# A change to a kernel

A Trainium2 kernel in Tile. Each change is traced through the code before it is run; then its result is given, and at the end why.

## The inputs

From the reference program:

~~~python
D_MODEL = 2048
BATCH = 1
SEQ = 256
DEPTH = 2
DEC_BATCH = 8
DEC_SEQ = 1
PAST_LEN = 1024
PAGE_SIZE = 128
MIX_WIDTH = D_MODEL
N_MEM = 256
MEM_HEADS = 4
MEM_HD = 128
MEM_Q_DIM = MEM_HEADS * MEM_HD
WINDOW = 128
SWA_HD = 64
SWA_Q_HEADS = (MIX_WIDTH - MEM_Q_DIM) // SWA_HD
SWA_KV_HEADS = 4
SWA_GROUP = SWA_Q_HEADS // SWA_KV_HEADS
SWA_Q_DIM = SWA_Q_HEADS * SWA_HD
SWA_KV_DIM = SWA_KV_HEADS * SWA_HD
N_BUCKETS = 32
MAX_DISTANCE = WINDOW
HG_DK = 128
HG_DV = 128
HG_HEADS = (MIX_WIDTH - MEM_Q_DIM) // HG_DV
HG_K_DIM = HG_HEADS * HG_DK
HG_V_DIM = HG_HEADS * HG_DV
HG_CHUNK = 64
N_SWA_LAYERS = (DEPTH + 1) // 2
N_HG_LAYERS = DEPTH // 2
SWA_SPLITS = (SWA_Q_DIM, SWA_KV_DIM, SWA_KV_DIM, MEM_Q_DIM, MIX_WIDTH)
HG_SPLITS = (HG_K_DIM, HG_K_DIM, HG_V_DIM, MEM_Q_DIM, MIX_WIDTH)
DEEPNORM_ALPHA = (2.0 * DEPTH) ** 0.25
DEEPNORM_BETA = (8.0 * DEPTH) ** -0.25
LN_EPS = 1e-5
RMS_EPS = 1e-6
kernel_name = 'swa_sink_hgrn2_memxattn_hybrid_step'
def setup_inputs(seed: int = 0) -> dict:
    key = jax.random.key(seed)
    ks = jax.random.split(key, 20)
    def nrm(k, shape, scale=1.0):
        return jax.random.normal(k, shape, jnp.float32) * scale
    win_buf = min(WINDOW, PAST_LEN)
    d_in = D_MODEL ** -0.5
    return {
        'x_prompt': nrm(ks[0], (BATCH, SEQ, D_MODEL)),
        'x_sample': nrm(ks[1], (DEC_BATCH, DEC_SEQ, D_MODEL)),
        'cache_mem_k': nrm(ks[2], (DEPTH, DEC_BATCH, N_MEM, MEM_HEADS, MEM_HD)),
        'cache_mem_v': nrm(ks[3], (DEPTH, DEC_BATCH, N_MEM, MEM_HEADS, MEM_HD)),
        'cache_swa_k': nrm(ks[4], (N_SWA_LAYERS, DEC_BATCH, win_buf, SWA_KV_HEADS, SWA_HD)),
        'cache_swa_v': nrm(ks[5], (N_SWA_LAYERS, DEC_BATCH, win_buf, SWA_KV_HEADS, SWA_HD)),
        'state_hgrn': nrm(ks[6], (N_HG_LAYERS, DEC_BATCH, HG_HEADS, HG_DK, HG_DV), 0.5),
        'mem_prompt': nrm(ks[7], (BATCH, N_MEM, D_MODEL)),
        'rel_bias': nrm(ks[8], (N_BUCKETS, SWA_Q_HEADS), 0.5),
        'swa_w_in': nrm(ks[9], (N_SWA_LAYERS, D_MODEL, sum(SWA_SPLITS)), d_in),
        'swa_sinks': nrm(ks[10], (N_SWA_LAYERS, SWA_Q_HEADS), 0.5),
        'hg_w_in': nrm(ks[11], (N_HG_LAYERS, D_MODEL, sum(HG_SPLITS)), d_in),
        'hg_lb_logits': nrm(ks[12], (DEPTH, HG_K_DIM)),
        'hg_norm_w': 1.0 + nrm(ks[13], (N_HG_LAYERS, HG_V_DIM), 0.02),
        'w_mem_k': nrm(ks[14], (DEPTH, D_MODEL, MEM_Q_DIM), d_in),
        'w_mem_v': nrm(ks[15], (DEPTH, D_MODEL, MEM_Q_DIM), d_in),
        'w_out': nrm(ks[16], (DEPTH, MIX_WIDTH, D_MODEL), DEEPNORM_BETA * MIX_WIDTH ** -0.5),
        'ln_w': 1.0 + nrm(ks[17], (DEPTH, D_MODEL), 0.02),
        'ln_b': nrm(ks[18], (DEPTH, D_MODEL), 0.02),
    }
def setup_inputs(seed=0):
    import zlib
    import numpy as np
    out = dict(_drawn_inputs(seed))
    spreads = {}
    factors = {'cache_mem_k': 4.951,
     'cache_mem_v': 3.771,
     'rel_bias': 3.549,
     'swa_sinks': 8.0,
     'hg_norm_w': 8.0}
    for name, (base, spread) in spreads.items():
        noise = np.random.default_rng([zlib.crc32(name.encode()), seed]).standard_normal(out[name].shape)
        drawn = base * np.exp(spread * noise) if base else spread * noise
        out[name] = jnp.asarray(drawn.astype(out[name].dtype))
    for name, factor in factors.items():
        out[name] = (out[name] * factor).astype(out[name].dtype)
    return out
~~~

## The kernel

This version passes the check below. Parts that the changes do not touch are left out, as marked.

~~~python
import math
from collections import deque
from contextlib import ExitStack, nullcontext
import numpy as np
import concourse.bass as bass
import concourse.tile as tile
from concourse import mybir
from concourse._compat import with_exitstack
F32 = mybir.dt.float32
F16 = mybir.dt.float16
I32 = mybir.dt.int32
AF = mybir.ActivationFunctionType
ALU = mybir.AluOpType
AX = mybir.AxisListType
P = 128
NC = 16
TP = 256
TS = 8
T = TP + TS
NQ = 12
WARM = 7
TA = 176
TB = T - TA
NSPLIT = 8
GR = 4
LROW = P * 287 + 32
NM = 4
HD = 12
NG1 = 8
LATER = tuple(range(6, HD))
SW = 1024.0
SA = 8.0
SP = 1024.0
SK = 2048.0
CP = 1.0 / (SW * SA)
CSWA = 0.125 / (SA * SA)
CMEM = (128.0 ** -0.5) / (SA * SA)
MASKED = -1.0e30
ALPHA = 4.0 ** 0.25
LN_EPS = 1e-5
RMS_EPS = 1e-6
HALVES = ((0, slice(0, 64), slice(64, P)), (1, slice(64, P), slice(0, 64)))
LEVELS = (1, 2, 4, 8, 16, 32, 64)
KEPT = P // 2 + 2 * TS
NMASK = (len(LEVELS) - 1) * 64
SM_LB = 0
SM_NORM = SM_LB + 2 * HD
SM_LNW = SM_NORM + HD
SM_LNB = SM_LNW + 2 * NC
SM_SINK = SM_LNB + 2 * NC
SM_N = SM_SINK + 26
class Stream:
    def __init__(self, nc, pool, nraw, nsplit):
        self.nc, self.pool = nc, pool
        self.nraw, self.nsplit = nraw, nsplit
        self.units = []
        self.raw = {}
        self.hl = {}
    def add(self, src, fn, scale=SW, pre=None, split=True, whole=False, home=None):
        self.units.append((src, fn, scale, pre, split, split and not whole, home))
    def parts(self, i):
        n = 4 if i == 0 else 2 if i < 4 else 1
        src = self.units[i][0]
        if isinstance(src, list):
            return [None]
        w = src.shape[1] // n
        return [slice(k * w, (k + 1) * w) for k in range(n)]
    def load(self, i):
        t = self.pool.tile([P, 2048], F32, tag="raw", name=f"raw{i}", bufs=self.nraw)
        for k, s in enumerate(self.parts(i)):
            if s is None:
                for home, src in self.units[i][0]:
                    self.nc.sync.dma_start(home(t), src)
                continue
            self.nc.sync.dma_start(t[:, s], self.units[i][0][:, s])
            if i < 4:
                self.after_load(i, k)
        self.raw[i] = t
    def prep(self, i):
        _, _, scale, _, split, _, home = self.units[i]
        raw = self.raw[i]
        if not split:
            self.hl[i] = raw
            return
        if home:
            hl = home(i)
        else:
            hl = self.pool.tile([P, 2, 2048], F16, tag="hl", name=f"hl{i}", bufs=self.nsplit)
        for k, s in enumerate(self.parts(i)):
            if i < 4:
                self.before_split(i, k)
# ... lines 92 to 98 left out
    def run(self, pump):
        n = len(self.units)
        loaded = prepped = 0
        free = 0
        def loads():
            nonlocal loaded
            while loaded < n and loaded < free + self.nraw:
                self.load(loaded)
                loaded += 1
        loads()
        for i in range(n):
            while prepped < min(loaded, i + self.nsplit):
                self.prep(prepped)
                if self.units[prepped][5] and free == prepped:
                    free += 1
                prepped += 1
                loads()
            self.units[i][1](self.hl.pop(i))
            del self.raw[i]
            while free < prepped and (free <= i or self.units[free][5]):
                free += 1
            loads()
            pump(i)
            if prepped < n and self.units[prepped][3] is not None:
                self.units[prepped][3](self.raw[prepped])
@with_exitstack
def trunk_kernel(
# ... lines 126 to 130 left out
    w_in0: bass.AP,
    w_in1: bass.AP,
    w_mk: bass.AP,
    w_mv: bass.AP,
    w_o: bass.AP,
    c_mk: bass.AP,
    c_mv: bass.AP,
    c_sk: bass.AP,
    c_sv: bass.AP,
    state: bass.AP,
    small: bass.AP,
    relb: bass.AP,
# ... lines 143 to 156 left out
):
    nc = tc.nc
    mm = nc.tensor.matmul
    cp = ctx.enter_context(tc.tile_pool(name="cp", bufs=1))
    ps = ctx.enter_context(tc.tile_pool(name="ps", bufs=1, space=bass.MemoryType.PSUM))
    dp = ctx.enter_context(tc.tile_pool(name="dp", bufs=1, space=bass.MemoryType.DRAM))
    def bank(tag, bufs, name):
        return ps.tile([P, 512], F32, tag=tag, name=name, bufs=bufs)
    stream = Stream(nc, cp, 4, 4)
    xres = cp.tile([P, NC, T], F32, name="xres")
    small_t = cp.tile([P, SM_N], F32, name="small_t")
    nc.gpsimd.dma_start(small_t, small)
    ident = cp.tile([P, P], F32, name="ident")
    nc.gpsimd.dma_start(ident, ident_d)
    ident16 = cp.tile([P, P], F16, name="ident16")
    l0 = ExitStack()
    pm = l0.enter_context(tc.tile_pool(name="pm", bufs=1))
    rel_t = pm.tile([33, 24], F32, name="rel_t")
    nc.gpsimd.memset(rel_t[32:33], MASKED)
    nc.gpsimd.dma_start(rel_t[0:32], relb)
    oneh_t = cp.tile([33, 383 + P], F32, tag="ms", name="oneh_t", bufs=2)
    nc.scalar.dma_start(oneh_t, onehot_d)
    sinks_t = small_t[: TS * NQ, SM_SINK + 24 :]
    ones_ln = cp.tile([P, P], F32, name="ones_ln")
    nc.vector.memset(ones_ln, 1.0 / 2048.0)
    nones = cp.tile([P, P], F32, name="nones")
    nc.gpsimd.memset(nones, -1.0 / P)
    ones_rms = cp.tile([P, P], F32, name="ones_rms")
    nc.vector.memset(ones_rms, 1.0 / 128.0)
    eps_rms = cp.tile([P, 1], F32, name="eps_rms")
    nc.vector.memset(eps_rms, RMS_EPS)
    nsink = pm.tile([P, 24], F32, name="nsink")
    nsinks = pm.tile([TS * NQ, 2], F32, name="nsinks")
    lb = cp.tile([P, HD], F32, name="lb")
    hl_lb = cp.tile([P, 4, HD], F32, name="hl_lb")
    lbw = cp.tile([P, 4, HD], F32, name="lbw")
    l_t = cp.tile([24, 383], F32, tag="ms", name="l_t", bufs=2)
    l_d = dp.tile([24, LROW], F32, name="l_d")[:, :]
    bias_s = pm.tile([P, 2, NQ], F32, name="bias_s")
    kept = {pi: dp.tile([P, 2, KEPT], F32, name=f"kept{pi}") for pi in sorted({h // 2 for h in LATER})}
    def small_work():
        with ExitStack() as behind:
            for first in (*stream.settled, first_mm[0]):
                behind.enter_context(tc.issue_after(first.ins))
            small_ops()
    def small_ops():
        nc.vector.tensor_copy(ident16, ident)
        nc.vector.tensor_scalar_mul(nsink, small_t[:, SM_SINK : SM_SINK + 24], -1.0)
        nc.vector.tensor_scalar_mul(nsinks, sinks_t, -1.0)
        lg = small_t[:, SM_LB : SM_LB + 2 * HD].rearrange("p (l h) -> p l h", l=2)
        nc.vector.tensor_tensor(lbw[:, 0], lg[:, 0], lg[:, 1], op=ALU.max)
        for l in range(2):
# ... lines 209 to 226 left out
    def split_all(items, scale):
        for hi, _, src in items:
            nc.scalar.activation(hi, src, AF.Copy, scale=scale)
        for hi, lo, src in items:
            nc.vector.scalar_tensor_tensor(lo, src, scale, hi, op0=ALU.mult, op1=ALU.subtract)
    def split_from(dst_hi, dst_lo, src, scale):
        split_all([(dst_hi, dst_lo, src)], scale)
    xhl = cp.tile([P, 2, NC, T], F16, name="xhl")
    mhl = pm.tile([P, 2, NC, TP], F16, name="mhl")
    mix = cp.tile([P, NC, T], F32, name="mix")
    bhl = mix.bitcast(F16).rearrange("p c (s t) -> p s c t", s=2)
    mqhl = cp.tile([P, 2, NM, T], F16, name="mqhl")
    mkhl = cp.tile([P, 2, NM, TP], F16, name="mkhl")
    mvhl = cp.tile([P, 2, 2, 512], F16, name="mvhl")
    def x_part(i, k):
        return slice(k, k + 1) if i == 0 else slice(4 * i + 2 * k, 4 * i + 2 * k + 2)
    def load_x(i, k):
        c = x_part(i, k)
        nc.sync.dma_start(xres[:, c], xT[:, c])
    def split_x(i, k):
        c = x_part(i, k)
        split_from(xhl[:, 0, c], xhl[:, 1, c], xres[:, c], SA)
    stream.after_load, stream.before_split = load_x, split_x
    warm = cp.tile([P, 512], F16, tag="ms", name="warm", bufs=2)
    nc.vector.memset(warm, 0.0)
    for i in range(WARM):
        heat = mm(bank("pv", 1, f"warm{i}"), warm[:, :P], warm, start=True, stop=True)
    side = deque()
    def pump(n):
        for _ in range(n):
            while side:
                try:
                    next(side[0])
                    break
                except StopIteration:
                    side.popleft()
            if not side:
                return
    def drain():
        while side:
            for _ in side.popleft():
                pass
    first_mm = []
    def passes(out, lhs, rhs, start, stop):
        mm(out, lhs(0), rhs(0), start=start, stop=False)
        mm(out, lhs(0), rhs(1), start=False, stop=False)
        return mm(out, lhs(1), rhs(0), start=False, stop=stop)
    def proj(hl, src, n, name, cols=slice(None), tag="pj"):
        w = hl.rearrange("p s (c f) -> p s c f", c=NC)
        pt = bank(tag, 2, name)
        for c in range(NC):
            passes(pt[:, :n], lambda s: w[:, s, c], lambda s: src[:, s, c, cols], c == 0, c == NC - 1)
        return pt[:, :n]
    p0 = l0.enter_context(tc.tile_pool(name="p0", bufs=1))
    qst = p0.tile([P, NQ, 2, TP], F16, name="qst")
    qss = p0.tile([P, 2, NQ, TS], F16, name="qss")
    kf = p0.tile([P, 2, T], F32, name="kf")
    kst = p0.tile([P, 2, 2, 2, TP], F16, name="kst")
    vf = p0.tile([P, 2, T], F32, name="vf")
    vhl = p0.tile([P, 2, 2, 256], F16, name="vhl")
    vsn = p0.tile([TS, 256], F32, name="vsn")
    tbias = {}
    def spread_bias(g):
        dst = bass.AP(tensor=l_d.tensor, offset=l_d.offset + g * 32 * 287, ap=[[LROW, 24], [288, 32], [1, 287]])
        src = l_t[:, 96 - 32 * g : 383 - 32 * g].unsqueeze(1).to_broadcast([24, 32, 287])
        nc.gpsimd.dma_start(dst, src)
    def load_bias(j):
        if j < NQ and j not in tbias:
            t = p0.tile([P, 2, 256], F32, tag="tb", name=f"tb{j}", bufs=2)
            src = bass.AP(tensor=l_d.tensor, offset=l_d.offset + 2 * j * LROW + 31, ap=[[287, P], [LROW, 2], [1, 256]])
            nc.sync.dma_start(t, src)
            tbias[j] = t
# ... lines 299 to 321 left out
    def k_done(p, pt):
        nc.scalar.activation(kf[:, p], pt, AF.Copy, scale=CP)
        split_all([(kst[own, 0, p, a], kst[own, 1, p, a], pt[own, :TP]) for a, own, _ in HALVES], 1.0 / SW)
        for a, own, other in HALVES:
            nc.vector.tensor_copy(kst[other, :, p, a], kst[own, :, p, a])
        if p == 1:
            nc.gpsimd.dma_start(kp_o, kf[:, :, P:TP])
    def v_done(p, pt):
        nc.scalar.activation(vf[:, p], pt, AF.Copy, scale=CP)
        if p == 1:
            nc.gpsimd.dma_start(vp_o, vf[:, :, P:TP])
    def v_rows(p):
        f = slice(p * P, (p + 1) * P)
        pt = bank("pt", 2, f"vt{p}")
        for n in range(2):
            nc.tensor.transpose(pt[:, n * P : (n + 1) * P], vf[:, p, n * P : (n + 1) * P], ident)
        nc.tensor.transpose(pt[:TS, 256:384], vf[:, p, TP:T], ident)
        src = pt[:, :256].rearrange("p (n f) -> p n f", n=2)
        split_from(vhl[:, 0, :, f], vhl[:, 1, :, f], src, SA)
        nc.vector.tensor_copy(vsn[:, f], pt[:TS, 256:384])
    def q_unit(j):
        def fn(hl):
            load_bias(j)
            load_bias(j + 1)
            pt = proj(hl, xhl, T, f"q{j}")
            halves = [(qst[own, j, a], qst[other, j, a], pt[own, :TP]) for a, own, other in HALVES]
            split_all(halves + [(qss[:, 0, j], qss[:, 1, j], pt[:, TP:T])], 1.0 / SW)
            side.append(swa_side(j))
        return fn
    def swa_side(j):
        pr = j // 6
        tb = tbias.pop(j)
        s = p0.tile([P, 2, 384], F32, tag="s", name=f"s{j}", bufs=2)
        nm = p0.tile([P, 2, 2], F32, tag="nm", name=f"nm{j}", bufs=2)
        z = p0.tile([P, 2, 2], F32, tag="z", name=f"z{j}", bufs=2)
        es = p0.tile([P, 2, 2], F32, tag="es", name=f"es{j}", bufs=2)
# ... lines 358 to 393 left out
        for a in range(2):
            phl[a] = p0.tile([P, 2, 384], F16, tag="phl", name=f"phl{j}_{a}", bufs=2)
# ... lines 396 to 412 left out
        o = p0.tile([P, 2, 2, 64], F32, tag="ob", name=f"ob{j}", bufs=1)
        nc.vector.tensor_tensor(o, pov, z.rearrange("p a n -> p n a").unsqueeze(3).to_broadcast([P, 2, 2, 64]), op=ALU.mult)
        def turn():
            for n in range(2):
                nc.tensor.transpose(po[:, TP + n * P : TP + (n + 1) * P], o[:, n].rearrange("p a d -> p (a d)"), ident)
            nc.scalar.activation(mix[:, j, :TP], po[:, TP:], AF.Copy, scale=1.0 / (SA * SP))
            done[0].add(j)
# ... lines 420 to 424 left out
    def finish():
        while turns:
            turns.pop()()
    pss = {}
    def sk_pre(raw):
        v = raw.rearrange("p (r b k) -> p r b k", r=2, b=TS)
        nc.vector.tensor_copy(v[:, :, :, 0], kf[:, :, TP:T])
        nc.gpsimd.dma_start(ks_o, raw)
    def sk_unit(hl):
# ... lines 434 to 447 left out
        st = p0.tile([P, 2, TS, NQ], F32, name="st_s")
# ... lines 449 to 455 left out
        R = TS * NQ
# ... lines 457 to 459 left out
        rows = p0.tile([R, 2, P], F32, tag="s", name="rows_sb", bufs=2)
        nm = p0.tile([R, 2], F32, name="nm_s")
        z = p0.tile([R, 2], F32, name="z_s")
        es = p0.tile([R, 2], F32, name="es_s")
# ... lines 464 to 477 left out
        phl = p0.tile([P, 2, 2, R], F16, name="phl_s")
# ... lines 479 to 481 left out
    def sv_pre(raw):
        v = raw.rearrange("p (b f) -> p b f", b=TS)
        for b in range(TS):
            nc.gpsimd.dma_start(v[0:1, b], vsn[b : b + 1])
        nc.gpsimd.dma_start(vs_o, raw)
    def sv_unit(hl):
# ... lines 488 to 505 left out
        done[0].add("swa")
    def mq_unit(h):
        def fn(hl):
            pt = proj(hl, xhl, T, f"mq{h}")
            split_from(mqhl[:, 0, h], mqhl[:, 1, h], pt, 1.0 / SW)
        return fn
    def mk_unit(l, h):
        def fn(hl):
            pt = proj(hl, mhl, TP, f"mk{l}{h}")
            f = cp.tile([P, TP], F32, tag="ms", name=f"mkf{l}{h}", bufs=2)
            nc.scalar.activation(f, pt, AF.Copy, scale=CP)
            nc.gpsimd.dma_start(mk_o[l, :, h], f)
            split_from(mkhl[:, 0, h], mkhl[:, 1, h], pt, 1.0 / SW)
        return fn
    mvp = {}
    def mv_unit(l, t):
        def fn(hl):
# ... lines 523 to 533 left out
            if t == 3:
                for m in range(2):
                    f = cp.tile([P, 512], F32, tag="ms", name=f"mvf{l}{m}", bufs=2)
# ... lines 537 to 540 left out
    def memp_side(l, h):
        sc = bank("sc", 2, f"msc{l}{h}")
        s = cp.tile([P, 2, TP], F32, tag="ms", name=f"ms{l}{h}", bufs=2)
        nm = cp.tile([P, 2], F32, tag="mnm", name=f"mnm{l}{h}", bufs=2)
        z = cp.tile([P, 2], F32, tag="mz", name=f"mz{l}{h}", bufs=2)
        scv = sc.rearrange("p (n m) -> p n m", n=2)
        for n in range(2):
            passes(scv[:, n], lambda i: mqhl[:, i, h, n * P : (n + 1) * P], lambda i: mkhl[:, i, h], True, True)
        nc.vector.tensor_reduce(nm, scv, axis=AX.X, op=ALU.max, negate=True)
        nc.vector.tensor_scalar_mul(nm, nm, CMEM)
        for n in range(2):
            nc.scalar.activation(s[:, n], scv[:, n], AF.Exp, bias=nm[:, n : n + 1], scale=CMEM, accum_out=z[:, n : n + 1])
        nc.vector.reciprocal(z, z)
        for n in range(2):
            nc.vector.tensor_scalar_mul(s[:, n], s[:, n], z[:, n : n + 1])
        yield
        pt = bank("pt", 2, f"mpt{l}{h}")
        for m in range(2):
            for n in range(2):
                nc.tensor.transpose(pt[:, m * 256 + n * P : m * 256 + (n + 1) * P], s[:, n, m * P : (m + 1) * P], ident)
        phl = cp.tile([P, 2, 512], F16, tag="mphl", name=f"mphl{l}{h}", bufs=2)
        split_from(phl[:, 0], phl[:, 1], pt, SP)
        po = bank("pv", 1, f"mpo{l}{h}")
        for m in range(2):
            passes(
                po[:, :TP],
                lambda i: mvhl[:, i, m, h * P : (h + 1) * P],
                lambda i: phl[:, i, m * 256 : (m + 1) * 256],
                m == 0,
                m == 1,
            )
        nc.scalar.activation(mix[:, NQ + h, :TP], po[:, :TP], AF.Copy, scale=1.0 / (SA * SP))
        done[l].add(NQ + h)
        yield
    mst = {}
    def ck_unit(l, t):
        def fn(hl):
            v = hl.rearrange("p s (b h m) -> p s b h m", b=2, h=NM)
# ... lines 579 to 592 left out
    def mems_soft(l):
        R = TS * NM
        sv = mst["s"][:, :128].rearrange("p (r s) -> p r s", s=2)
        st = cp.tile([P, 2 * R], F32, tag="mst", name=f"mst{l}")
# ... lines 597 to 600 left out
        rows = cp.tile([R, TP], F32, tag="mrows", name=f"mrows{l}")
        nm = cp.tile([R, 1], F32, tag="mrnm", name=f"mrnm{l}")
        z = cp.tile([R, 1], F32, tag="mrz", name=f"mrz{l}")
# ... lines 604 to 611 left out
        phl = cp.tile([P, 2 * R, 2], F16, tag="msphl", name=f"msphl{l}")
        split_from(phl[:, :, 0], phl[:, :, 1], pb[:, : 2 * R], SP)
        mst["p"] = phl
    def cv_unit(l, t):
        def fn(hl):
            v = hl.rearrange("p s (b m f) -> p s b m f", b=2, m=2)
            R = TS * NM
# ... lines 619 to 630 left out
            if t == 3:
                so = cp.tile([P, NM, TS], F32, tag="mso", name=f"msos{l}")
# ... lines 633 to 636 left out
    def gate_unit(l, j):
        def fn(hl):
            pt = proj(hl, xhl, T, f"g{l}{j}")
            a = cp.tile([P, T], F32, tag="sil", name=f"sil{l}{j}", bufs=3)
            silu2(a, pt)
            fin[l].append((a, j))
            if len(fin[l]) >= 3:
                gate_fin(l)
        return fn
    fin = {0: deque(), 1: deque()}
    done = {0: set(), 1: set()}
    def gate_fin(l):
        a, j = fin[l].popleft()
        while j not in done[l]:
            pump(1)
        assert (("swa" if l == 0 else j) if j < NQ else "mem") in done[l]
        gate_by(a, mix[:, j], j)
    def gate_by(a, b, j):
        nc.vector.scalar_tensor_tensor(a, a, 0.5 * CP * SA, b, op0=ALU.mult, op1=ALU.mult)
        nc.scalar.activation(bhl[:, 0, j], a, AF.Copy)
        nc.vector.tensor_tensor(bhl[:, 1, j], a, bhl[:, 0, j], op=ALU.subtract)
    def silu2(out, pt):
        nc.scalar.activation(out, pt, AF.Tanh, scale=0.5 * CP)
        nc.vector.scalar_tensor_tensor(out, out, 1.0, pt, op0=ALU.add, op1=ALU.mult)
    acc, steps = {}, {}
    room = xhl.bitcast(F32).rearrange("p s c t -> p (s c t)")
    def out_part(l, i, hl, cols, tag="pj", first=False):
        n = len(range(*cols.indices(T)))
        pt = proj(hl, bhl, n, f"o{l}{i}_{cols.start}", cols, tag)
        with tc.high_priority(400) if first else nullcontext():
            residual(l, i, cols, n, pt)
    def residual(l, i, cols, n, pt):
# ... lines 669 to 679 left out
        else:
            sq = cp.tile([P, T], F32, tag="sq", name=f"sq{l}{i}_{cols.start}", bufs=2)
# ... lines 682 to 688 left out
    def out_unit(l, i):
        def fn(hl):
            if i == 0:
                drain()
                while fin[l]:
                    gate_fin(l)
                for s in range(2):
                    acc[s] = cp.tile([P, T], F32, tag="mphl", name=f"acc{l}{s}", bufs=2)
            if l == 0 or i < NC - NSPLIT:
                out_part(l, i, hl, slice(0, T))
            else:
                held[i] = hl
                out_part(l, i, hl, slice(0, TA))
            if i == NC - 1:
                if l == 0:
                    side.append(layer_norm())
                else:
                    finish_tokens()
        return fn
    held = {}
    H2 = {}
    def hold(i):
        if "p" not in H2:
            l1.close()
            H2["p"] = l2.enter_context(tc.tile_pool(name="p2", bufs=1))
        return H2["p"].tile([P, 2, 2048], F16, tag="held", name=f"held{i}", bufs=NSPLIT)
# ... lines 715 to 736 left out
    def ln_scalars(l, i):
        k = l * NC + i
        return (small_t[:, o + k : o + k + 1] for o in (SM_LNW, SM_LNB))
    def layer_norm():
        def homes(k):
            tags = ("mean", "sil", 3), ("rstd", "sil", 3), ("r0", "sq", 2)
            return [cp.tile([P, T], F32, tag=tag, name=f"{n}{k}", bufs=bufs) for n, tag, bufs in tags]
# ... lines 744 to 756 left out
        def homes(n, at):
            return lambda k: [room[:, at + j * n : at + (j + 1) * n] for j in range(3)]
        def spread(t, n):
            return t.unsqueeze(1).to_broadcast([P, GR, n])
        def group(g):
            return slice(g * GR, (g + 1) * GR)
        first, rest = slice(0, TA), slice(TA, T)
        mean, rstd = norm_factors(1, first, homes(TA, NC * TB))
        def first_group(g, summed, squared):
            z = xres[:, group(g), first]
            nc.vector.tensor_tensor(z, z, spread(mean, TA), op=ALU.subtract)
            with tc.issue_after(summed.ins):
                nc.vector.tensor_tensor(z, z, spread(rstd, TA), op=ALU.mult)
            with tc.issue_after(squared.ins):
                for i in range(g * GR, (g + 1) * GR):
                    w, b = ln_scalars(1, i)
                    nc.scalar.activation(xres[:, i, first], xres[:, i, first], AF.Identity, bias=b, scale=w)
            nc.sync.dma_start(ya_o[:, group(g)], z)
# ... lines 775 to 782 left out
        def centre(mean, var):
            for g in centred:
                tc.keep_in_program_order(mm(centred[g], ident, xres[:, group(g), rest], start=True, stop=False))
            for g in centred:
                mm(centred[g], nones, spread(mean, TB), start=False, stop=True)
            with tc.issue_after(var.ins):
                for g in range(half):
                    z = xres[:, group(g), rest]
                    nc.vector.tensor_tensor(z, z, spread(mean, TB), op=ALU.subtract)
# ... lines 792 to 803 left out
    def mem_unit(q):
        def fn(raw):
            v = raw.rearrange("p (c m) -> p c m", c=8)
            split_from(mhl[:, 0, 8 * q : 8 * q + 8], mhl[:, 1, 8 * q : 8 * q + 8], v, SA)
        return fn
    NB0 = {"q": 0, "mq": 12, "g": 16}
    NB1 = {"q": 0, "f": 12, "v": 24, "mq": 36, "g": 40}
    def wb(w, i):
        return w[i].rearrange("p c f -> p (c f)")
    for g in range(4):
        stream.add(w_kv[:, g], kv_unit(g))
    for j in range(NQ):
        stream.add(wb(w_in0, NB0["q"] + j), q_unit(j))
        if j in (6, 9):
            q = (j - 6) // 3
            stream.add(memT[:, 8 * q : 8 * q + 8].rearrange("p c m -> p (c m)"), mem_unit(q), split=False)
    for h in range(NM):
        stream.add(wb(w_in0, NB0["mq"] + h), mq_unit(h))
        if h == 0:
            stream.add(c_sk, sk_unit, SA, sk_pre)
    for h in range(NM):
        stream.add(wb(w_mk[0], h), mk_unit(0, h))
        if h == 1:
            stream.add(c_sv, sv_unit, SA, sv_pre)
    for t in range(4):
        stream.add(wb(w_mv[0], t), mv_unit(0, t))
    def with_side(fn, gens):
        def f(hl):
            fn(hl)
            side.extend(g() for g in gens)
        return f
    n_mem0 = len(stream.units)
    stream.units[n_mem0 - 1] = (
        stream.units[n_mem0 - 1][0],
        with_side(stream.units[n_mem0 - 1][1], [lambda h=h: memp_side(0, h) for h in range(NM)]),
        *stream.units[n_mem0 - 1][2:],
    )
    gates = {0: [lambda j=j: stream.add(wb(w_in0, NB0["g"] + j), gate_unit(0, j)) for j in range(NC)]}
    gates[0][0]()
    gates[0][1]()
    for t in range(4):
        stream.add(c_mk[0, t], ck_unit(0, t), SA)
        gates[0][2 + t]()
    gates[0][6]()
    for t in range(4):
        stream.add(c_mv[0, t], cv_unit(0, t), SA)
        gates[0][7 + t]()
    for j in range(11, NC):
        gates[0][j]()
    for i in range(NC):
        stream.add(wb(w_o[0], i), out_unit(0, i))
    for h in range(NM):
        stream.add(wb(w_mk[1], h), mk_unit(1, h))
    for t in range(4):
        stream.add(wb(w_mv[1], t), mv_unit(1, t))
    l1 = ExitStack()
    l2 = ExitStack()
    H = {}
    def open_l1():
        l0.close()
        p1 = l1.enter_context(tc.tile_pool(name="p1", bufs=1))
        H["p"] = p1
        H["mask"] = p1.tile([P, NMASK], I32, name="mask_t")
        nc.gpsimd.dma_start(H["mask"], mask_d)
        H["sel"] = p1.tile([P, TS, P], F16, name="sel_t")
        nc.gpsimd.dma_start(H["sel"], sel_d)
        H["qk"] = [p1.tile([P, 2, 2, 2, TP], F16, name=f"qk16_{i}") for i in range(4)]
        H["ones"] = p1.tile([P, P], F16, name="ones16")
        nc.gpsimd.memset(H["ones"], 0.125)
        H["vs"] = [p1.tile([P, P], F16, name=f"vs{i}") for i in range(2)]
        for t in [*(t[:, :, 1] for t in H["qk"]), *H["vs"]]:
            nc.gpsimd.memset(t, 0.0)
    def f_unit(h):
        def fn(hl):
            if h == 0:
                drain()
                open_l1()
            p1 = H["p"]
            pt = proj(hl, xhl, T, f"f{h}")
            i = h % 2
            if i == 0:
                cur["fg"] = p1.tile([P, 2, T], F32, tag="fg", name=f"fg{h}", bufs=2)
                cur["qk"] = p1.tile([P, 2, 2, TP], F32, tag="qk32", name=f"qk32_{h}", bufs=2)
                cur["kk"] = p1.tile([P, 2, TS], F32, tag="kk", name=f"kk{h}", bufs=2)
                cur["ks8"] = p1.tile([P, 2, TS], F32, tag="ks8", name=f"ks8{h}", bufs=2)
            fg, kk, ks8 = cur["fg"][:, i], cur["kk"][:, i], cur["ks8"][:, i]
            th = p1.tile([P, T], F32, tag="th", name=f"th{h}", bufs=2)
            nc.scalar.activation(th, pt, AF.Tanh, scale=0.5 * CP)
            half, mid, half_k, nhalf_k = (hl_lb[:, k, h : h + 1] for k in range(4))
            nc.scalar.activation(fg, th, AF.Identity, bias=mid, scale=half)
            nc.scalar.activation(cur["qk"][:, 1, i], th[:, :TP], AF.Identity, bias=half_k, scale=nhalf_k)
            nc.scalar.activation(kk, th[:, TP:T], AF.Identity, bias=half_k, scale=nhalf_k)
            nc.vector.tensor_scalar_mul(ks8, kk, 1.0 / (SA * SK))
        return fn
    cur = {}
    def hq_unit(h):
        def fn(hl):
            p1 = H["p"]
            pt = proj(hl, xhl, T, f"hq{h}")
            if h % 2 == 0:
                cur["q"] = p1.tile([P, 2, T], F32, tag="hq", name=f"hqs{h}", bufs=2)
            silu2(cur["q"][:, h % 2], pt)
            if h % 2 == 1:
                side.append(hg_side(h // 2, cur["q"], cur["vn"], cur["fg"], cur["qk"]))
        return fn
    later, due = [], []
    def hv_unit(h):
        def fn(hl):
            p1 = H["p"]
            i = h % 2
            pt = proj(hl, xhl, T, f"hv{h}")
            if i == 0:
                cur["vn"] = p1.tile([P, 2, 2, P], F32, tag="vn", name=f"vn{h}", bufs=2)
                cur["vr"] = p1.tile([P, 2, KEPT], F32, tag="vr", name=f"vr{h}", bufs=2)
                cur["vt"] = p1.tile([P, 2, T], F32, tag="vt", name=f"hvt{h}", bufs=1)
            vt = cur["vt"][:, i]
            vs = H["vs"][i]
            nc.scalar.activation(vt, pt, AF.Copy, scale=CP)
            split_from(vs[:, :TS], vs[:, TS : 2 * TS], pt[:, TP:T], 1.0 / SW)
            vn, vr = cur["vn"], cur["vr"]
            later.append(lambda: hv_rows(h, vt, vs, vn, vr))
        return fn
    def hv_rows(h, vt, vs, vn, vr):
        i = h % 2
        pt = bank("pt", 2, f"hvp{h}")
        for c in range(2):
            nc.tensor.transpose(pt[:, c * P : (c + 1) * P], vt[:, c * P : (c + 1) * P], ident)
        nc.scalar.activation(vn[:, i].rearrange("p c v -> p (c v)"), pt[:, :256], AF.Copy)
        p16 = ps.tile([P, P], F16, tag="pt", name=f"hvr{h}", bufs=2)
        nc.tensor.transpose(p16, vs, ident16)
        nc.vector.tensor_copy(vr[:, i, : P // 2].bitcast(F16), p16)
    def early_gate(j):
        def fn(hl):
            silu2(mix[:, j], proj(hl, xhl, T, f"g1{j}"))
        return fn
    osb = {}
    def halves_of(t, h):
        a, n = t[:, 0, 0, h : h + 1], TP // (2 * h)
        inner = [[TP, 2], [2, n]] if h == 1 else [[2 * h, 2 * n], [1, h]]
        return bass.AP(tensor=a.tensor, offset=a.offset, ap=[list(a.ap[0]), [2 * TP - h, 2], *inner])
    def hg_side(pi, q, vn, fg, qk):
        p1, mask = H["p"], H["mask"]
        h0 = 2 * pi
        qa, K = qk[:, 0], qk[:, 1]
        Q = q[:, :, :TP]
        st = p1.tile([P, 4, P], F32, tag="st", name=f"st{pi}", bufs=1)
        prod = p1.tile([P, 2 * TP], F32, tag="prod", name=f"prod{pi}", bufs=1)
        f = fg[:, :, :TP].rearrange("p i (n s) -> p i n s", s=2)
        off = 0
        def prepare(h):
# ... lines 954 to 964 left out
            if h < 64:
                nc.vector.tensor_tensor(nxt, f[:, :, :, 0], f[:, :, :, 1], op=ALU.mult)
            else:
                nc.vector.scalar_tensor_tensor(nxt, f[:, :, :, 0], 1.0 / SK, f[:, :, :, 1], op0=ALU.mult, op1=ALU.mult)
            off += 2 * n
# ... lines 970 to 972 left out
        def products(h, sc):
            t = H["qk"][LEVELS.index(h) % 4]
            q5 = t[:, :, 0].rearrange("p l i (c n s t) -> p l i c n s t", c=2, s=2, t=h)
            for hc in range(4):
                i, c = hc // 2, hc % 2
                passes(
                    sc[:, hc * 64 : (hc + 1) * 64],
                    lambda s: t[:, s, 1, i, c * P : (c + 1) * P],
                    lambda s: q5[:, s, i, c, :, 1],
                    True,
                    True,
                )
        def keep(h, sc):
            li = LEVELS.index(h)
            mk = mask[:, li * 64 : (li + 1) * 64].rearrange("p (n t) -> p n t", t=h).unsqueeze(1)
            nc.vector.copy_predicated(
                st.rearrange("p a (n s t) -> p a n s t", s=2, t=h)[:, :, :, 1],
                mk.to_broadcast([P, 4, 64 // h, h]),
                sc.rearrange("p (a n t) -> p a n t", a=4, t=h),
            )
        pd = bank("sc", 2, f"hd{pi}")
        for hc in range(4):
            i, s = hc // 2, slice((hc % 2) * P, (hc % 2 + 1) * P)
# ... lines 996 to 1008 left out
        for now, ahead in (((1, 2), (4, 8)), ((4, 8), (16, 32)), ((16, 32), (64,))):
            sc = bank("sc", 2, f"hs{pi}_{now[0]}")
            halves = [(h, sc[:, 256 * k : 256 * k + 256]) for k, h in enumerate(now)]
            for h, half in halves:
                products(h, half)
# ... lines 1014 to 1017 left out
            for h in ahead[1:]:
                prepare(h)
                yield
        sc = bank("sc", 2, f"hs{pi}_64")
        products(64, sc[:, :256])
        nc.scalar.activation(st[:64, :, 64:], sc[:64, :256].rearrange("p (a t) -> p a t", a=4), AF.Copy)
        eg = nxt[:, :, 1]
        qe = qa[:, :, P:TP]
        pk = bank("pt", 2, f"pk{pi}")
        for hc in range(4):
            nc.tensor.transpose(pk[:, hc * P : (hc + 1) * P], K[:, hc // 2, (hc % 2) * P : (hc % 2 + 1) * P], ident)
        kn = p1.tile([P, 4, P], F32, tag="kn", name=f"kn{pi}", bufs=1)
        nc.scalar.activation(kn.rearrange("p a k -> p (a k)"), pk, AF.Copy, scale=1.0 / SK)
        yield
        pu = bank("pt", 2, f"pu{pi}")
        for hc in range(4):
            mm(pu[:, hc * P : (hc + 1) * P], kn[:, hc], vn[:, hc // 2, hc % 2], start=True, stop=True)
        puv = pu.rearrange("p (i c v) -> p i c v", i=2, c=2)
        s1 = p1.tile([P, 2, P], F32, tag="s1", name=f"s1{pi}", bufs=2)
        s2 = p1.tile([P, 2, P], F32, tag="s2", name=f"s2{pi}", bufs=2)
# ... lines 1038 to 1041 left out
        yield
        po = bank("pv", 1, f"hpo{pi}")
        for i in range(2):
            mm(po[:, i * TP : i * TP + P], vn[:, i, 0], st[:, 2 * i], start=True, stop=True)
            mm(po[:, i * TP + P : (i + 1) * TP], vn[:, i, 1], st[:, 2 * i + 1], start=True, stop=False)
            mm(po[:, i * TP + P : (i + 1) * TP], s1[:, i], qe[:, i], start=False, stop=True)
        o = osb[pi]
        nc.scalar.activation(o[:, :, :TP], po.rearrange("p (i t) -> p i t", i=2), AF.Copy, scale=0.5 * CP)
        sqs = []
        for i in range(2):
            sq = p1.tile([P, T], F32, tag="osq", name=f"osq{pi}{i}", bufs=2)
            nc.scalar.activation(sq, o[:, i], AF.Square)
            sqs.append(sq)
        yield
        for i, sq in enumerate(sqs):
            pm = bank("sc", 2, f"rms{pi}{i}")
            mm(pm[:, :T], ones_rms, sq, start=True, stop=True)
            logs = nc.scalar.activation(sq, pm[:, :T], AF.Ln, bias=eps_rms)
        for i, sq in enumerate(sqs):
            with tc.issue_after(logs.ins):
                nc.scalar.activation(sq, sq, AF.Exp, scale=-0.5)
            h = h0 + i
            scaled = mix[:, h] if h >= NG1 else sq
            nc.vector.scalar_tensor_tensor(
                scaled, o[:, i], small_t[:, SM_NORM + h : SM_NORM + h + 1], sq, op0=ALU.mult, op1=ALU.mult
            )
            if h < NG1:
                gate_by(sq, mix[:, h], h)
            done[1].add(h)
        yield
    def update(h, R, vr, fgs, ks8, sel):
        for g in range(2):
            pvb = bank("pt", 2, f"vb{h}{g}")
            for bb in range(4):
                mm(pvb[:, bb * P : (bb + 1) * P], sel[:, 4 * g + bb], vr, start=True, stop=True)
            for bb in range(4):
                b = 4 * g + bb
                s = R[:, b]
                nc.scalar.activation(s, s, AF.Copy, scale=fgs[:, b : b + 1])
                nc.vector.scalar_tensor_tensor(
                    s, pvb[:, bb * P : (bb + 1) * P], ks8[:, b : b + 1], s, op0=ALU.mult, op1=ALU.add
                )
        nc.gpsimd.dma_start(ss_o[h // 2, :, h % 2 * TS * P : (h % 2 + 1) * TS * P], R.rearrange("p b v -> p (b v)"))
    late_sel = []
    def update_unit(h):
        def fn(raw):
            if not late_sel:
                late_sel.append(cp.tile([P, TS, P], F16, tag="ms", name="late_sel", bufs=2))
                nc.sync.dma_start(late_sel[0], sel_d)
            R = raw[:, : TS * P].rearrange("p (b v) -> p b v", b=TS)
            k = raw[:, TS * P : TS * P + KEPT]
            update(h, R, k[:, : P // 2].bitcast(F16), k[:, P // 2 : P // 2 + TS], k[:, P // 2 + TS :], late_sel[0])
        return fn
    def state_unit(h):
        def fn(hl):
            p1 = H["p"]
            pi, i = h // 2, h % 2
            raw = stream.raw[state_at[h]][:, : TS * P]
            R = raw.rearrange("p (b v) -> p b v", b=TS)
            v = hl[:, :, : TS * P].rearrange("p s (b v) -> p s b v", b=TS)
            vr, fgs, ks8 = cur["vr"][:, i, : P // 2].bitcast(F16), cur["fg"][:, i, TP:T], cur["ks8"][:, i]
            qs, vts = (cur[n][:, i, TP:T] for n in ("q", "vt"))
            ks = cur["kk"][:, i]
            if i == 0:
                osb[pi] = p1.tile([P, 2, T], F32, tag="osb", name=f"osb{pi}", bufs=2)
            qk = p1.tile([P, TS], F32, tag="qk", name=f"qk{h}", bufs=2)
            qf = p1.tile([P, TS], F32, tag="qf", name=f"qf{h}", bufs=2)
            qfh = p1.tile([P, TS, 2], F16, tag="qfh", name=f"qfh{h}", bufs=2)
            nc.vector.scalar_tensor_tensor(qf, qs, SA * 0.5 * CP, fgs, op0=ALU.mult, op1=ALU.mult)
            nc.vector.scalar_tensor_tensor(qk, qs, 8.0 * 0.5 * CP / SK, ks, op0=ALU.mult, op1=ALU.mult)
            qkh = p1.tile([P, 2, TS], F16, tag="qkh", name=f"qkh{h}", bufs=2)
            nc.scalar.activation(qkh[:, 0], qk, AF.Copy)
            nc.vector.tensor_tensor(qkh[:, 1], qk, qkh[:, 0], op=ALU.subtract)
            nc.scalar.activation(qfh[:, :, 0], qf, AF.Copy)
            nc.vector.tensor_tensor(qfh[:, :, 1], qf, qfh[:, :, 0], op=ALU.subtract)
            po = bank("ms", 1, f"hos{h}")
            pov = po[:, : 2 * TS].rearrange("p (b s) -> p b s", s=2)
            for b in range(TS):
                mm(pov[:, b], v[:, 0, b], qfh[:, b], start=True, stop=False)
                mm(pov[:, b, 0:1], v[:, 1, b], qfh[:, b, 0:1], start=False, stop=True)
            pq = po[:, 2 * TS : 3 * TS]
            for s in range(2):
                mm(pq, H["ones"], qkh[:, s], start=s == 0, stop=s == 1)
            nc.vector.tensor_reduce(qf, pov, axis=AX.X, op=ALU.add)
            nc.vector.tensor_tensor(qk, pq, vts, op=ALU.mult)
            nc.vector.scalar_tensor_tensor(osb[pi][:, i, TP:T], qf, 1.0 / (SA * SA), qk, op0=ALU.mult, op1=ALU.add)
            if h in LATER:
                tail = cur["vr"][:, i, P // 2 :]
                nc.vector.tensor_copy(tail[:, :TS], fgs)
                nc.vector.tensor_copy(tail[:, TS:], ks8)
                nc.gpsimd.dma_start(kept[pi][:, i], cur["vr"][:, i])
                return
            update(h, R, vr, fgs, ks8, H["sel"])
        return fn
    state_at = {}
    for pi in range(HD // 2):
        for part, unit in (("f", f_unit), ("v", hv_unit)):
            for i in range(2):
                stream.add(wb(w_in1, NB1[part] + 2 * pi + i), unit(2 * pi + i))
        for h in (2 * pi, 2 * pi + 1):
            stream.add(wb(w_in1, NB1["q"] + h), hq_unit(h))
            state_at[h] = len(stream.units)
            stream.add(state[pi][:, (h % 2) * TS * P : (h % 2 + 1) * TS * P], state_unit(h), SA, whole=h not in LATER)
            if h < NG1:
                stream.add(wb(w_in1, NB1["g"] + h), early_gate(h))
    for h in range(NM):
        stream.add(wb(w_in1, NB1["mq"] + h), mq_unit(h))
    def mem1_sides(fn):
        return with_side(fn, [lambda h=h: memp_side(1, h) for h in range(NM)])
    u = stream.units[-1]
    stream.units[-1] = (u[0], mem1_sides(u[1]), *u[2:])
    def g1(j):
        stream.add(wb(w_in1, NB1["g"] + j), gate_unit(1, j))
    late = deque(range(NG1, NC))
    for n, (c, unit, t) in enumerate([(c_mk, ck_unit, t) for t in range(4)] + [(c_mv, cv_unit, t) for t in range(4)]):
        stream.add(c[1, t], unit(1, t), SA)
        if late and (late[0] < NQ or n == 7 or late[0] < NQ + 2 and n > 3):
            g1(late.popleft())
    while late:
        g1(late.popleft())
    for i in range(NC):
        stream.add(wb(w_o[1], i), out_unit(1, i), home=hold if i >= NC - NSPLIT else None)
        if i % 2 == 0 and i // 2 < len(LATER):
            h = LATER[i // 2]
            srcs = [
                (lambda t: t[:, : TS * P], state[h // 2][:, (h % 2) * TS * P : (h % 2 + 1) * TS * P]),
                (lambda t: t[:, TS * P : TS * P + KEPT], kept[h // 2][:, h % 2]),
            ]
            stream.add(srcs, update_unit(h), split=False)
    def after(i):
        if i == 1:
            small_work()
        if i == 4:
            for p in range(2):
                v_rows(p)
# ... lines 1177 to 1185 left out
def _swa_heads():
    out = []
    for j in range(NQ):
        for a in range(2):
            out.append((2 * (j // 6) + a) * 6 + j % 6)
    return out
def _bucket(d):
    n = np.maximum(d, 0)
    nf = np.maximum(n, 1).astype(np.float32)
    big = 16 + (np.log(nf / np.float32(16)) / np.float32(math.log(8.0)) * np.float32(16)).astype(np.int32)
    return np.where(n < 16, n, np.minimum(big, 31))
def _constants():
# ... lines 1198 to 1207 left out
    m = np.zeros((P, NMASK), np.int32)
    for i, h in enumerate(LEVELS[:-1]):
        col = np.arange(64)
        t = (col // h) * 2 * h + h + col % h
# ... lines 1212 to 1219 left out
def _blocks(w):
    k, n = w.shape
    return np.ascontiguousarray(w.reshape(k // P, P, n // P, P).transpose(2, 1, 0, 3))
def layout(x):
# ... lines 1224 to 1233 left out
    a["w_in0"] = _blocks(np.concatenate([w[:, hcols], w[:, 2048:2560], w[:, 2560:][:, perm]], 1))
    a["w_in1"] = _blocks(x["hg_w_in"][0])
    a["w_mk"] = np.stack([_blocks(x["w_mem_k"][l]) for l in range(2)])
    a["w_mv"] = x["w_mem_v"].reshape(2, 4, 4, P, 512).transpose(0, 1, 3, 2, 4)
    a["w_o"] = np.stack([_blocks(x["w_out"][0][perm]), _blocks(x["w_out"][1])])
    ck = x["cache_mem_k"].reshape(2, 4, 2, 256, 4, 128)
    a["c_mk"] = ck.transpose(0, 1, 5, 2, 4, 3).reshape(2, 4, P, 2048)
    cv = x["cache_mem_v"].reshape(2, 4, 2, 2, 128, 512)
    a["c_mv"] = cv.transpose(0, 1, 4, 2, 3, 5).reshape(2, 4, P, 2048)
    sk = x["cache_swa_k"][0].reshape(8, 128, 2, 2, 64)
    a["c_sk"] = sk.transpose(3, 4, 2, 0, 1).reshape(P, 2048)
    a["c_sv"] = x["cache_swa_v"][0].reshape(8, 128, 256).transpose(1, 0, 2).reshape(P, 2048)
    st = x["state_hgrn"][0].reshape(8, 6, 2, 128, 128)
    a["state"] = st.transpose(1, 3, 2, 0, 4).reshape(6, P, 2048)
    lbl = x["hg_lb_logits"].reshape(2, HD, P).transpose(2, 0, 1).reshape(P, 2 * HD)
    nw = x["hg_norm_w"][0].reshape(HD, P).T
    lnw = x["ln_w"].reshape(2, NC, P).transpose(2, 0, 1).reshape(P, 2 * NC)
    lnb = x["ln_b"].reshape(2, NC, P).transpose(2, 0, 1).reshape(P, 2 * NC)
    sinks = x["swa_sinks"][0][heads]
    rows = np.resize(sinks.reshape(NQ, 2), (P, 2))
    a["small"] = np.concatenate([lbl, nw, lnw, lnb, np.broadcast_to(sinks, (P, 24)), rows], 1)
    a["relb"] = x["rel_bias"][:, heads]
    a.update(_constants())
    return {k: np.ascontiguousarray(v) for k, v in a.items()}
OUTS = {
    "ya": (P, NC, TA),
    "yb": (P, NC, TB),
    "mk": (2, P, NM, TP),
    "mv": (2, P, 2, 512),
    "kp": (P, 2, P),
    "vp": (P, 2, P),
    "sp": (P, HD, P),
    "ks": (P, 2048),
    "vs": (P, 2048),
    "ss": (6, P, 2048),
}
def unlayout(r):
# ... lines 1271 to 1274 left out
    def tk(a):
        return a.transpose(2, 1, 0).reshape(1, 1, P, 4, 64)
    sp = r["sp"].transpose(1, 0, 2)[None, None]
    ks = r["ks"].reshape(2, 64, 2, 8, P)[..., order].transpose(3, 4, 2, 0, 1).reshape(1, 8, P, 4, 64)
    vs = r["vs"].reshape(P, 8, 4, 64)[order].transpose(1, 0, 2, 3)[None]
    ss = r["ss"].reshape(6, P, 2, 8, P).transpose(3, 0, 2, 1, 4).reshape(1, 8, HD, P, P)
    outs = (y[None, :TP], y[TP:, None], mk, mv, tk(r["kp"]), tk(r["vp"]), sp, ks, vs, ss)
    return tuple(np.ascontiguousarray(o) for o in outs)
INS = [
    "xT", "memT", "w_kv", "w_in0", "w_in1", "w_mk", "w_mv", "w_o", "c_mk", "c_mv", "c_sk", "c_sv",
    "state", "small", "relb", "ident", "onehot", "mask", "sel",
]
def kernel(**inputs):
# ... lines 1288 to 1292 left out
    data = layout(inputs)
    for name in INS:
        a = data[name]
        arrays[f"in_{name}"] = a
        args.append(nc.dram_tensor(f"in_{name}", a.shape, mybir.dt.from_np(a.dtype), kind="ExternalInput").ap())
    for name, shape in OUTS.items():
        args.append(nc.dram_tensor(f"out_{name}", shape, F32, kind="ExternalOutput").ap())
# ... lines 1300 to 1304 left out
~~~

## The check

Each version is built for the chip and then run in the instruction-level simulator with its race detector on. The run must end, and the outputs must be finite and agree with the reference within bounds. A version can fail by a data race, a semaphore race, a deadlock, NaN or inf, wrong values, a read of memory that it has not written, or a refusal by the build. The simulator fills memory that was never written with NaN and refuses most reads of bytes that still belong to an earlier tile. Tile gives a tile its slot at its first write; tiles of one tag take their slots in the order in which the code first writes them, while other ready work may be reordered; a deadlock over slots is found when the kernel is built.

## Change 1, to the kernel above

~~~diff
--- before.py
+++ after.py
@@ -26,8 +26,8 @@
 LROW = P * 287 + 32
 NM = 4
 HD = 12
-NG1 = 8
-LATER = tuple(range(6, HD))
+EARLY = (0, 2, 3, 6)
+LATER = tuple(range(4, HD))
 SW = 1024.0
 SA = 8.0
 SP = 1024.0
@@ -1061,11 +1061,11 @@
             with tc.issue_after(logs.ins):
                 nc.scalar.activation(sq, sq, AF.Exp, scale=-0.5)
             h = h0 + i
-            scaled = mix[:, h] if h >= NG1 else sq
+            scaled = sq if h in EARLY else mix[:, h]
             nc.vector.scalar_tensor_tensor(
                 scaled, o[:, i], small_t[:, SM_NORM + h : SM_NORM + h + 1], sq, op0=ALU.mult, op1=ALU.mult
             )
-            if h < NG1:
+            if h in EARLY:
                 gate_by(sq, mix[:, h], h)
             done[1].add(h)
         yield
@@ -1134,31 +1134,48 @@
             update(h, R, vr, fgs, ks8, H["sel"])
         return fn
     state_at = {}
-    for pi in range(HD // 2):
+    def w1(part, i, fn):
+        stream.add(wb(w_in1, NB1[part] + i), fn)
+    def state_of(h):
+        state_at[h] = len(stream.units)
+        stream.add(state[h // 2][:, (h % 2) * TS * P : (h % 2 + 1) * TS * P], state_unit(h), SA, whole=h not in LATER)
+    def gate_of(h):
+        w1("g", h, early_gate(h) if h in EARLY else gate_unit(1, h))
+    def cache(c, unit, t):
+        stream.add(c[1, t], unit(1, t), SA)
+    def mem1_sides(fn):
+        return with_side(fn, [lambda h=h: memp_side(1, h) for h in range(NM)])
+    w1("f", 0, f_unit(0))
+    for h in range(NM):
+        w1("mq", h, mem1_sides(mq_unit(h)) if h == NM - 1 else mq_unit(h))
+    cache(c_mk, ck_unit, 0)
+    w1("f", 1, f_unit(1))
+    cache(c_mk, ck_unit, 1)
+    cache(c_mk, ck_unit, 2)
+    w1("v", 0, hv_unit(0))
+    cache(c_mk, ck_unit, 3)
+    w1("v", 1, hv_unit(1))
+    w1("q", 0, hq_unit(0))
+    cache(c_mv, cv_unit, 0)
+    cache(c_mv, cv_unit, 1)
+    gate_of(0)
+    cache(c_mv, cv_unit, 2)
+    cache(c_mv, cv_unit, 3)
+    w1("q", 1, hq_unit(1))
+    state_of(0)
+    state_of(1)
+    for pi in range(1, HD // 2):
         for part, unit in (("f", f_unit), ("v", hv_unit)):
             for i in range(2):
-                stream.add(wb(w_in1, NB1[part] + 2 * pi + i), unit(2 * pi + i))
+                w1(part, 2 * pi + i, unit(2 * pi + i))
         for h in (2 * pi, 2 * pi + 1):
-            stream.add(wb(w_in1, NB1["q"] + h), hq_unit(h))
-            state_at[h] = len(stream.units)
-            stream.add(state[pi][:, (h % 2) * TS * P : (h % 2 + 1) * TS * P], state_unit(h), SA, whole=h not in LATER)
-            if h < NG1:
-                stream.add(wb(w_in1, NB1["g"] + h), early_gate(h))
-    for h in range(NM):
-        stream.add(wb(w_in1, NB1["mq"] + h), mq_unit(h))
-    def mem1_sides(fn):
-        return with_side(fn, [lambda h=h: memp_side(1, h) for h in range(NM)])
-    u = stream.units[-1]
-    stream.units[-1] = (u[0], mem1_sides(u[1]), *u[2:])
-    def g1(j):
-        stream.add(wb(w_in1, NB1["g"] + j), gate_unit(1, j))
-    late = deque(range(NG1, NC))
-    for n, (c, unit, t) in enumerate([(c_mk, ck_unit, t) for t in range(4)] + [(c_mv, cv_unit, t) for t in range(4)]):
-        stream.add(c[1, t], unit(1, t), SA)
-        if late and (late[0] < NQ or n == 7 or late[0] < NQ + 2 and n > 3):
-            g1(late.popleft())
-    while late:
-        g1(late.popleft())
+            w1("q", h, hq_unit(h))
+            state_of(h)
+            if h in EARLY:
+                gate_of(h)
+    last = (HD - 2, HD - 1)
+    for j in [j for j in range(NC) if j not in EARLY and j not in last] + list(last):
+        gate_of(j)
     for i in range(NC):
         stream.add(wb(w_o[1], i), out_unit(1, i), home=hold if i >= NC - NSPLIT else None)
         if i % 2 == 0 and i // 2 < len(LATER):
~~~

### Trace

**Step 1. The hunks.**
- Constants: `NG1 = 8` becomes `EARLY = (0, 2, 3, 6)`, and `LATER` grows from heads 6..11 to 4..11. This touches the DRAM tiles `kept`, the `whole` flags and the update units in the output phase.
- `hg_side`: the target of the normalised output and the `gate_by` call now test `h in EARLY`. This touches `mix[:, h]` and `sq`.
- Stream order: layer 1 now begins f0, mq0..3, ck0, f1, ck1, ck2, v0, ck3, v1, q0, cv0, cv1, g0, cv2, cv3, q1, s0, s1. Pairs 1..5 follow, then twelve late gates. This touches `mqhl`, PSUM tag `ms`, `cur`, `osb`, `sil`, `mix` and the raw slots.

**Step 2. Does any weight block get lost or doubled?** Query, forget and value blocks 0 and 1 are added by hand, and pairs 1..5 add 2..11. mq is 0..3. Early gates are 0, then 2, 3 and 6. The late list is 1, 4, 5, 7, 8, 9, 12, 13, 14, 15, 10, 11. That makes 4 + 12 = 16 gates. Caches give ck 0..3 and cv 0..3 once each, and states give 0..11 once each. The counts agree.

**Step 3. Is `xhl` ready when mq runs earlier?** `out_unit(0, 15)` does `side.append(layer_norm())`. The first new unit is still f0, whose `if h == 0: drain(); open_l1()` comes before every mq. `open_l1` closes `l0`, which holds `mhl`. Its last readers, mk and mv of layer 1, are streamed before f0. The order holds.

**Step 4. Can mq overwrite live `mqhl`, or ck read it early?** The layer-0 `memp_side` generators were finished by the `drain()` in `out_unit(0, 0)`. ck0 comes after mq3, so all four new `mqhl` blocks precede it. `mkhl` and `mvhl` were rewritten by the layer-1 mk and mv units before f0. `mem1_sides` is attached only to h = 3, so its generators begin after all four queries.

**Step 5. Does writing memory heads into `mix` early harm layer 0?** `memp_side(1, h)` writes `mix[:, NQ + h, :TP]`, rows 12..15. The previous readers are the `bhl` views in `out_unit(0, i)`, traced earlier, and the aliased accesses are on a tile whose dependencies are tracked. Later writers of rows 12..15 in those columns are the gates 12..15. `hg_side` touches only rows 0..11.

**Step 6. Is the one-buffer PSUM tag `ms` shared badly?** `mst["s"]` lives across ck units, whose allocation lines are left out. The printed user of `bank("ms", 1, ...)` is `state_unit`. The first state now follows cv3, so it cannot fall between ck0 and cv3. The interleaved f1, v0, v1, q0, g0 and q1 use `pj`; `hv_rows` uses `pt`. The printed tags total pj 2, pt 2, sc 2, pv 1, ms 1, exactly 8 banks, unchanged.

**Step 7. `cur` for pair 0.** f0 allocates `fg`, `qk`, `kk` and `ks8`, and f1 fills index 1. v0 allocates `vn`, `vr` and `vt`; v1 fills index 1. q0 allocates `q`; q1 fills index 1 and appends `hg_side(0)`. s0 and s1 then read `cur`. f2 is the first to replace an entry, after s1. `vt` has one buffer, and v2 is also after s1. `hv_rows` is deferred through `later`; the servicing lines are left out, but seven units lie between v1 and s0, whereas formerly only q0 did.

**Step 8. Does `hg_side(0)` reach `o = osb[pi]` before s0 makes it, or square it before s1?** s0 and s1 are now one and two units after q1; for pairs 1..5 only the odd state follows. Before `osb`, the generator passes visible yields: the ones after `prepare(8)` and `prepare(32)`, one after `kn`, one after `s1`, plus left-out ones. The pump count is in left-out lines. With one or two steps per unit, at most four are taken before s1, and four are already visible before `osb`. The margin is not fully printed, but no failure is shown.

**Step 9. Does the side work fall behind two-buffer tags?** The four memory generators have two visible yields each, and fourteen units lie between mq3 and q1. Gaps between later appends are 9, 9, 8 and 8 units where they were 10, 10, 9 and 8 or so. `fg`, `qk32`, `vn` and `hq` each have `bufs=2`, so a generator may trail by about a pair. The two longest-running pairs, 4 and 5, already had eight-unit periods. The total yield count is left out; a small residual risk stays.

**Step 10. Who writes `mix[:, h]` before each gate?** For h = 0, g0 runs before q1 creates the generator. For 2 and 3, gates follow their states, and gate 3 is two units after q3; the gate read is in the generator's last section, after all its level products. For 6, the gate precedes q7. For the other heads `scaled = mix[:, h]`, and `gate_unit(1, h)` reads it in `gate_fin`.

**Step 11. Can `gate_fin` spin for ever?** The third late gate pops j = 1, and `while j not in done[l]: pump(1)` needs `hg_side(0)`, which is queued long before. Middle pop j = 12: `memp_side(1, 0)` adds 12, and `"mem"` must come from cv3, whose closing lines are left out but which is already past. Last pops j = 10, 11: `hg_side(5)` was appended at q11. All are reachable. `sil` has three buffers, and the pop occurs at three entries, so the fourth gate finds a released one.

**Step 12. Heads 4 and 5 in `LATER`.** `kept` gets key 2 from `sorted({h // 2 for h in LATER})`. Their states have `whole=False`, so the raw slot may be freed after the split. `state_unit` reads `v` from `hl`, and `R` is used only by `update`, after the `return`. `stream.raw[...]` is deleted only after the unit ran. `kept[2][:, 0]` and `[:, 1]` are both written in full: 64 words from `p16`, 8 from `fgs`, 8 from `ks8`, which is KEPT = 80.

**Step 13. Eight updates in the output phase.** `i // 2 < 8` gives i = 0..14, heads 4..11; previously six. The new ones follow o12 and o14, so all precede o15 and `finish_tokens`. Each load fills raw columns 0..1023 and 1024..1103, the exact range `update_unit` reads. `ss_o` is written once per head: 0..3 by `state_unit`, 4..11 here. `split=False` frees raw only at execution; with `free` at least i, four slots still let `loaded` reach i + 4. `late_sel` is in `cp`, so `l1.close()` does not touch it.

**Step 14. Tag `ms` in `cp`.** `memp_side(1, h)` takes its tiles well before `late_sel`; the drain in `out_unit(1, 0)` ends all generators first. `late_sel` is 2048 bytes, as before. No SBUF tag grows; only DRAM grows by one `kept` tile.

**Step 15. Weighing.** No printed line leads to a failure. The riskiest new access is s0 and s1 following q1, read by `hg_side(0)` through `osb[0]`; the yields before `o = osb[pi]` cover it. Next is the shared `ms` bank, closed by placing `state_of(0)` after cv3. The left-out pump count is the main remaining doubt. The forecast is that the version passes.

Verdict before the run: it passes the check (chance of passing: 84 in 100).

### Result

The version passed the check.

## Why change 1 passed

A near version read memory that it had not written, or went out of bounds:

~~~text
RuntimeError: Attempt to read data for sbuf tensor fg2_6927 (id: 464) accessed memory that's potentially conflicting with
  - qst_122 (line 281, id: 30)
~~~

From that version to this one:

~~~diff
--- before.py
+++ after.py
@@ -1164,11 +1164,9 @@
     w1("q", 1, hq_unit(1))
     state_of(0)
-    w1("f", 2, f_unit(2))
     state_of(1)
     for pi in range(1, HD // 2):
         for part, unit in (("f", f_unit), ("v", hv_unit)):
             for i in range(2):
-                if pi > 1 or (part, i) != ("f", 0):
-                    w1(part, 2 * pi + i, unit(2 * pi + i))
+                w1(part, 2 * pi + i, unit(2 * pi + i))
         for h in (2 * pi, 2 * pi + 1):
             w1("q", h, hq_unit(h))
~~~

The easiest thing to break is the shared dictionary `cur`, in the order state 0, state 1, f2. `f_unit(h)` with an even `h` replaces `cur["fg"]`, `cur["kk"]` and `cur["ks8"]` with new tiles, and writes only index 0 of them. `state_unit(1)` looks the tiles up when it runs: `cur["fg"][:, i, TP:T]` and `cur["kk"][:, i]`, with `i` equal to 1. Here `state_of(1)` stands before the loop `for pi in range(1, HD // 2)`, whose first unit is `w1(part, 2 * pi + i, unit(2 * pi + i))` for f2. State 1 therefore still finds the tiles that f0 and f1 filled.

The near version put `w1("f", 2, f_unit(2))` between `state_of(0)` and `state_of(1)`. State 1 then took index 1 of the tile named `fg2`, which only f3 would write. The message names a read of `fg2_6927` over bytes that belonged to `qst_122`, a tile of the closed pool `p0`, so it fits exactly. Reads of `kk` and `ks8` would be misdirected the same way; that follows from the code and no run shows it. The rule comes from the code (late lookup in `cur`) and from the checker's message.

On a chip. No chip run of this version is shown, and a pass in the simulator leaves that open.

The trace in hindsight. Step 7 decided it: "f2 is the first to replace an entry, after s1".

Step 9 has two false counts. "fourteen units lie between mq3 and q1": thirteen do. Pairs 4 and 5 "already had eight-unit periods": the old distance from q7 to q9 was nine, and only q9 to q11 was eight.

Step 15 ranks `osb[0]` as the riskiest access and leaves out the `cur` order that the near version broke. Its cover, from step 8, rests on the left-out pump count. Steps 6, 7, 9 and 11 also lean on left-out lines, for `mst["s"]`, the servicing of `later`, the yields and `"mem"`. The pass settles those doubts for the checker's run.

To carry over. When a unit that looks up tiles in a shared dictionary is reordered, check that no unit replacing those entries comes before it, and that the index it reads has been written in the tile then bound.
